# A change to a kernel

A Trainium2 kernel in Tile for eight cores. Each change is traced through the code before it is run; then its result is given, and at the end why.

## The inputs

From the reference program:

~~~python
D_MODEL = 1024
BATCH = 1
SEQ = 512
DEPTH = 2
CTX_LEN = 256
GRID_W = 64
EPS = 1e-6
D_CONV = 512
CONV_WIDTH = 31
GLA_HEADS = 4
GLA_DK = 64
GLA_DV = 128
GLA_QK = GLA_HEADS * GLA_DK
GLA_V = GLA_HEADS * GLA_DV
GLA_RANK = 16
GLA_GATE_NORM = 16.0
GLA_CHUNK = 64
ATT_HEADS = 8
ATT_KV_HEADS = 2
ATT_GROUP = ATT_HEADS // ATT_KV_HEADS
ATT_HD = 64
ATT_Q = ATT_HEADS * ATT_HD
ATT_KV = ATT_KV_HEADS * ATT_HD
ATT_BLOCK = 128
ROPE_AXIS_DIM = ATT_HD // 2
ROPE_THETA = 10000.0
IN_SPLITS = (D_CONV, D_CONV, D_CONV,
             GLA_QK, GLA_QK, GLA_V, GLA_V, GLA_RANK, GLA_RANK,
             ATT_Q, ATT_KV, ATT_KV, ATT_Q,
             D_MODEL, D_MODEL, D_MODEL)
N_IN = sum(IN_SPLITS)
kernel_name = 'hybrid_flow_block'
_drawn_inputs = setup_float32
def setup_float32(seed: int = 0) -> dict:
    key = jax.random.key(0)
    ks = jax.random.split(key, 22)
    def nrm(k, shape, s):
        return jax.random.normal(k, shape, jnp.float32) * s
    return {
        'x': nrm(ks[0], (BATCH, SEQ, D_MODEL), 1.0),
        'c': nrm(ks[1], (BATCH, D_MODEL), 1.0),
        'ctx': nrm(ks[2], (BATCH, CTX_LEN, D_MODEL), 1.0),
        'c_ctx': nrm(ks[3], (D_MODEL,), 1.0),
        'norm_g': 1.0 + nrm(ks[4], (DEPTH, D_MODEL), 0.02),
        'w_mod': nrm(ks[5], (DEPTH, D_MODEL, 3 * D_MODEL), 0.5 * D_MODEL ** -0.5),
        'b_mod': nrm(ks[6], (DEPTH, 3 * D_MODEL), 0.01),
        'w_in': nrm(ks[7], (DEPTH, D_MODEL, N_IN), D_MODEL ** -0.5),
        'b_in': nrm(ks[8], (DEPTH, N_IN), 0.01),
        'conv_dw_w': nrm(ks[9], (DEPTH, CONV_WIDTH, D_CONV), CONV_WIDTH ** -0.5),
        'conv_dw_b': nrm(ks[10], (DEPTH, D_CONV), 0.01),
        'conv_ln_g': 1.0 + nrm(ks[11], (DEPTH, D_CONV), 0.02),
        'conv_ln_b': nrm(ks[12], (DEPTH, D_CONV), 0.01),
        'w_conv_out': nrm(ks[13], (DEPTH, D_CONV, D_MODEL), D_CONV ** -0.5),
        'gla_w_gate': nrm(ks[14], (DEPTH, 2, GLA_RANK, GLA_QK), GLA_RANK ** -0.5),
        'gla_b_gate': nrm(ks[15], (DEPTH, 2, GLA_QK), 0.1),
        'gla_norm_g': 1.0 + nrm(ks[16], (DEPTH, GLA_DV), 0.02),
        'w_gla_out': nrm(ks[17], (DEPTH, GLA_V, D_MODEL), GLA_V ** -0.5),
        'q_norm_g': 1.0 + nrm(ks[18], (DEPTH, ATT_HD), 0.02),
        'k_norm_g': 1.0 + nrm(ks[19], (DEPTH, ATT_HD), 0.02),
        'w_attn_out': nrm(ks[20], (DEPTH, ATT_Q, D_MODEL), ATT_Q ** -0.5),
        'w_out': nrm(ks[21], (DEPTH, D_MODEL, D_MODEL), D_MODEL ** -0.5),
    }
def setup_float32(seed=0):
    import zlib
    import numpy as np
    out = dict(_drawn_inputs(seed))
    spreads = {}
    factors = {'ctx': 2.929,
     'c_ctx': 3.007,
     'norm_g': 8.0,
     'b_mod': 6.623,
     'b_in': 8.0,
     'conv_dw_b': 8.0,
     'conv_ln_g': 8.0,
     'conv_ln_b': 8.0,
     'gla_b_gate': 8.0,
     'gla_norm_g': 8.0,
     'q_norm_g': 8.0,
     'k_norm_g': 8.0}
    for name, (base, spread) in spreads.items():
        noise = np.random.default_rng([zlib.crc32(name.encode()), seed]).standard_normal(out[name].shape)
        drawn = base * np.exp(spread * noise) if base else spread * noise
        out[name] = jnp.asarray(drawn.astype(out[name].dtype))
    for name, factor in factors.items():
        out[name] = (out[name] * factor).astype(out[name].dtype)
    return out
def setup_inputs():
    return {k: jnp.asarray(v).astype(jnp.bfloat16) for k, v in setup_float32(0).items()}
~~~

## The kernel

This version passes the check below. Parts that the changes do not touch are left out, as marked.

~~~python
import ml_dtypes
import numpy as np
import concourse.bass as bass
from concourse import mybir
BF = mybir.dt.bfloat16
FH = mybir.dt.float16
F32 = mybir.dt.float32
ACT = mybir.ActivationFunctionType
OP = mybir.AluOpType
AX = mybir.AxisListType
P = 128
NC_ = 8
D = 1024
KT = 8
TX = 512
TC = 256
T = TX + TC
EPS = 1e-6
GROUPS = [list(range(8))]
C_QK, C_V, C_CONV, C_GATE, C_AG, C_Q, C_K, C_M = 0, 128, 256, 384, 512, 640, 768, 896
NCOL = 1280
R_B = 32
R_QKG, R_GNG, R_LNG, R_LNB, R_DWB = 52, 54, 56, 64, 72
A8 = ("core_a", "core_b", "hbm")
A4 = ("core_a", "core_b")
def input_shard_spec():
    return {
        "w_mod": (None, None, A8),
        "b_mod": (None, A8),
        "conv_dw_w": (None, None, A8),
        "conv_dw_b": (None, A8),
        "gla_w_gate": (None, None, None, A4),
        "gla_b_gate": (None, None, A4),
    }
# ... lines 35 to 58 left out
    sel = np.zeros((P, 2), np.float32)
    sel[0, 0] = sel[2, 0] = sel[1, 1] = sel[3, 1] = 1.0
# ... lines 61 to 63 left out
LNX = "natural_log_exp_and_others"
EXT = "exp_and_others"
def kernel(tc, ins, outs):
# ... lines 67 to 79 left out
    with es:
        cst = es.enter_context(tc.sbuf_pool(name="cst", bufs=1))
        wk = es.enter_context(tc.sbuf_pool(name="wk", bufs=1))
# ... lines 83 to 85 left out
            def __init__(self, e):
                self.e = e
            def __getattr__(self, name):
                f = getattr(self.e, name)
                def g(*a, **k):
                    r = f(*a, **k)
                    return tc.keep_in_program_order(r) if pinned[0] else r
                return g
        V, S, G, TE = Pin(nc.vector), Pin(nc.scalar), Pin(nc.gpsimd), Pin(nc.tensor)
        def preload(name):
            tc.keep_in_program_order(S.preload_act_table_set(name))
        def big(name, dt=F32):
            return ps.tile([P, 1024], dt, name=name, tag="big", bufs=3)
        def sml(name, dt=F32):
            return ps.tile([P, 512 if dt == F32 else 1024], dt, name=name, tag="sml", bufs=2)
        eyeh = cst.tile([P, P], FH, name="eyeh")
        rowt1 = wk.tile([32, P], BF, name="rowt1", tag="rowt1")
# ... lines 103 to 105 left out
        tb = cst.tile([P, bt.shape[1]], BF, name="tb")
        S.dma_start(out=tb[:], in_=bt_d[:, :])
        mF, mB, nmF, nmB, blk, eye = [tb[:, 128 * i:128 * i + 128] for i in range(6)]
        id2 = tb[:, 768:832]
        S.copy(out=eyeh[:], in_=eye)
        wmod = [None, None]
        def load_wmod(l, tag):
            wm = wk.tile([P, KT, 384], BF, name="wm", tag=tag)
            nc.sync.dma_start(out=wm[:], in_=ins["w_mod"][l].rearrange("(k p) n -> p k n", p=P))
            wmod[l] = wm
        load_wmod(0, "gay")
        bmod = wk.tile([1, 2, 384], BF, name="bmod")
        S.dma_start(out=bmod[:], in_=ins["b_mod"][:, :].unsqueeze(0))
        tf1 = cst.tile([P, ft1.shape[1]], F32, name="tf1")
        S.dma_start(out=tf1[:], in_=f1_d[:, :])
        rot, eyef, sel = tf1[:, 0:128], tf1[:, 128:256], tf1[0:4, 256:258]
        xn = wk.tile([P, 6, D], BF, name="xn", tag="h")
        for q_ in range(2):
# ... lines 124 to 127 left out
        SEG_A = ((C_QK, sp * 64 + 3104, 64), (C_QK + 64, kv_ * 64 + 3616, 64), (C_AG, sp * 64 + 3872, 64), (C_AG + 64, None, 32))
        SEG_B = ((C_V, sp * 64 + 2048, 64), (C_V + 64, kv_ * 64 + 3744, 64),
# ... lines 130 to 132 left out
        def load_seg(wt, l, segs):
            for dst, off, w in segs:
                src = src_w[l][:, :, 3072:3104] if off is None else src_w[l][:, :, bass.ds(off, w)]
                nc.sync.dma_start(out=wt[:, :, dst:dst + w], in_=src)
        def hold(ap, src):
            nc.gpsimd.tensor_copy(out=ap, in_=src)
        wt0 = cst.tile([P, KT, NCOL], BF, name="win0", tag="win")
        wins = [wt0]
        tf2 = cst.tile([P, ft2.shape[1]], F32, name="tf2")
        cosT, sinT = tf2[:, 0:512], tf2[:, 512:1024]
        rowa = wk.tile([16, P], BF, name="rowa")
        rowb = wk.tile([P, P], BF, name="rowb")
        G.memset(rowa[:], 0.0)
        G.memset(rowb[:], 0.0)
        wu = cst.tile([33, 2, P], BF, name="wu")
        G.memset(wu[:], 0.0)
        def brow(t_, r, c0, base, step, n, off, w=64):
            if n == 1:
                return G.dma_start(out=t_[r:r + 2, c0:c0 + w], in_=b_in[:, bass.ds(off + base, w)])
            return G.dma_start(out=t_[r:r + 2 * n, c0:c0 + w],
                        in_=b_in[:, base:base + step * n].rearrange("l (s c) -> s l c", s=n)[:, :, bass.ds(off, w)])
        def load_rows_a():
            h, kv = gp // 2, gp // 4
            brow(rowa, 0, 0, 3104, 0, 1, gp * 64)
            brow(rowa, 0, 64, 3616, 128, 2, kv * 64)
            brow(rowa, 4, 0, 3872, 0, 1, gp * 64)
            G.dma_start(out=rowa[4:6, 64:96], in_=b_in[:, 3072:3104])
            for d_ in range(2):
                G.dma_start(out=wu[16 * d_:16 * d_ + 16, :, 64 * d_:64 * d_ + 64], in_=ins["gla_w_gate"][:, d_].rearrange("l r c -> r l c"))
            G.dma_start(out=wu[32:33, :, :].rearrange("o l (d c) -> o l d c", d=2), in_=ins["gla_b_gate"][:, :, :].unsqueeze(0))
            brow(rowa, 2, 0, 2048, 0, 1, gp * 64)
# ... lines 164 to 177 left out
        epsc = cst.tile([P, 3], F32, name="epsc")
# ... lines 179 to 182 left out
        hl = cst.tile([1, 4], BF, name="hl")
# ... lines 184 to 187 left out
        t1 = sml("t1", BF)
        TE.transpose(t1[:, 0:32], rowt1[:, :], eye[0:32, 0:32])
        colA = cst.tile([P, 32], F32, name="colA")
        V.tensor_copy(out=colA[:], in_=t1[:, 0:32])
        cth = wk.tile([P, 16], F32, name="cth")
        V.tensor_scalar(out=cth[:], in0=colA[:, 0:16], scalar1=-80.0, scalar2=None, op0=OP.max)
        S.activation(cth[:], cth[:], ACT.Exp, scale=-1.0)
        V.tensor_scalar(out=cth[:], in0=cth[:], scalar1=1.0, scalar2=None, op0=OP.add)
        V.reciprocal(cth[:], cth[:])
        V.tensor_tensor(out=cth[:], in0=cth[:], in1=colA[:, 0:16], op=OP.mult)
        cs = cst.tile([P, KT, 4], FH, name="cs")
        V.tensor_copy(out=cs[:, :, 0:2], in_=cth[:].rearrange("p (j k) -> p k j", j=2))
        V.tensor_tensor(out=cs[:, :, 2:4], in0=cth[:].rearrange("p (j k) -> p k j", j=2), in1=cs[:, :, 0:2], op=OP.subtract)
        mevs = [None, None]
        def mod_mm(l, alloc=sml):
            pm = alloc("pm")
            for k in range(KT):
                TE.matmul(pm[0:4, 0:384], cs[:, k, :], wmod[l][:, k, :], start=(k == 0), stop=False)
            TE.matmul(pm[0:4, 0:384], hl[:], bmod[:, l, :], start=False, stop=True)
            return pm
        def mod_send(l, tags, pm):
            mine = wk.tile([4, 2, 384], FH, name="mmine", tag="mmine")
            (S.copy if l else V.tensor_copy)(out=mine[:, 0, :], in_=pm[0:4, 0:384])
            V.tensor_tensor(out=mine[:, 1, :], in0=pm[0:4, 0:384], in1=mine[:, 0, :], op=OP.subtract)
            every = [wk.tile([4, NC_, 384], FH, name=f"mevery{a_}", tag=tags[a_]) for a_ in range(2)]
            with tc.collective(replica_groups=GROUPS, shared_outs=[t_[:] for t_ in every], sems=2) as cc:
                incs = [cc.remote_dma_broadcast_einops(every[a_][:], mine[:, a_, :], remote_sem=cc.sems[a_], repeat="R p f -> S p R f") for a_ in range(2)]
                for a_ in range(2):
                    cc.wait_inc(cc.sems[a_], incs[a_], acquire=[every[a_][:]])
            mevs[l] = every
            return mine
        def mod_cols(l, g0, g1, name):
            ev = mevs[l]
            pc = sml("pc")
            for g in range(g0, g1):
                for a_ in range(2):
                    TE.matmul(pc[:, 2 * g:2 * g + 2], ev[a_][:, g // 3, (g % 3) * P:(g % 3) * P + P], sel16[:], start=(a_ == 0), stop=(a_ == 1))
            m = cst.tile([P, g1 - g0, 2], F32, name=f"{name}{l}")
            V.tensor_copy(out=m[:].rearrange("p a b -> p (a b)"), in_=pc[:, 2 * g0:2 * g1])
            return m
        def mod_scale(l, m):
            A = cst.tile([P, KT, 2], F32, name=f"modA{l}")
            V.tensor_scalar(out=A[:], in0=m[:, 8:16, :], scalar1=1.0, scalar2=None, op0=OP.add)
            V.tensor_tensor(out=A[:], in0=A[:], in1=colA[:, 16 + 8 * l:24 + 8 * l].unsqueeze(2).to_broadcast([P, KT, 2]), op=OP.mult)
            return A
        def mod_recv(l):
            m = mod_cols(l, 0, 16, "mod")
            return m, mod_scale(l, m)
        def mod_gate_row():
            ev = mevs[1]
            gb = cst.tile([64, D], FH, name="gateb")
            selx = cst.tile([4, 64], FH, name="selx")
            V.tensor_copy(out=selx[:], in_=sel[:, 0:1].to_broadcast([4, 64]))
            pg = big("pg")
            for c0, c1, r, f in ((0, 256, 5, 128), (256, 512, 6, 0), (512, 640, 6, 256), (640, 1024, 7, 0)):
                for a_ in range(2):
                    TE.matmul(pg[0:64, c0:c1], selx[:], ev[a_][:, r, f:f + c1 - c0], start=(a_ == 0), stop=(a_ == 1))
            S.activation(gb[:], pg[0:64, :], ACT.Copy, scale=0.5)
            return gb
        sel16 = cst.tile([4, 2], FH, name="sel16")
        V.tensor_copy(out=sel16[:], in_=sel)
        ss = wk.tile([P, 6], F32, name="ss")
        sqa = wk.tile([P, D], F32, name="sqa", tag="pe")
        sqv = wk.tile([P, D], F32, name="sqv", tag="pay")
        def sumsq(n):
            if n % 2:
                S.activation(sqa[:], xn[:, n, :], ACT.Square, accum_out=ss[:, n:n + 1])
            else:
                V.scalar_tensor_tensor(out=sqv[:], in0=xn[:, n, :], scalar=1.0, in1=xn[:, n, :], op0=OP.mult, op1=OP.mult, accum_out=ss[:, n:n + 1])
        sumsq(0)
        sumsq(1)
        mine0 = mod_send(0, ("he0", "he1"), mod_mm(0))
        wcols = wt0[0:4, 0, :].rearrange("p (s c) -> p s c", c=64)[:, :, 0:1]
        G.tensor_copy(out=wcols, in_=mine0[0:4, 1, 0:20].unsqueeze(2))
        G.tensor_copy(out=tf2[0:4, 0:1], in_=mine0[0:4, 1, 0:1])
        load_seg(wt0, 0, SEG_A)
# ... lines 264 to 269 left out
        xT = wk.tile([P, KT, T], BF, name="xT", tag="xT")
        def xpose(src, idn, k, dt):
            tp = big("tp", dt) if k % 2 == 0 else sml("tp", dt)
            for n in range(6):
                TE.transpose(tp[:, n * P:(n + 1) * P], src[:, n, k * P:(k + 1) * P], idn)
            return tp
        def xT_k(k):
            tp = xpose(xn, eye, k, BF)
            (V.tensor_copy if k % 2 else S.copy)(out=xT[:, k, :], in_=tp[:, 0:T])
        xT_k(0)
        xT_k(1)
        lnr = wk.tile([P, 6], F32, name="lnr")
        S.activation(lnr[:], ss[:], ACT.Ln, bias=eps_c, scale=1.0 / D)
        rr = wk.tile([P, 6], F32, name="rr")
        S.activation(rr[:], lnr[:], ACT.Exp, scale=-0.5)
        xT_k(2)
        xr = wk.tile([P, 6, D], FH, name="xr", tag="xr")
# ... lines 287 to 296 left out
        h = wk.tile([P, KT, T], FH, name="h", tag="h")
        whi = wk.tile([P, 2, KT, P], FH, name="whi", tag="pay")
        wlo = wk.tile([P, 2, KT, P], FH, name="wlo", tag="pe")
# ... lines 300 to 307 left out
        rh = wk.tile([P, 2, 6], FH, name="rh")
        V.tensor_copy(out=rh[:, 0, :], in_=rr[:])
        V.tensor_tensor(out=rh[:, 1, :], in0=rr[:], in1=rh[:, 0, :], op=OP.subtract)
        t2 = sml("t2", BF)
        TE.transpose(t2[:, 0:16], rowa[:, :], eye[0:16, 0:16])
        cola = cst.tile([P, 16], F32, name="cola")
        V.tensor_copy(out=cola[:], in_=t2[:, 0:16])
        w32s = [wk.tile([P, KT, P], F32, name="w32", tag=("gay", "he0")[j]) for j in range(2)]
# ... lines 316 to 318 left out
        shl = wk.tile([P, KT, 4], FH, name="shl")
        V.tensor_copy(out=shl[:, :, 0:2], in_=m0[:, 0:8, :])
        V.tensor_tensor(out=shl[:, :, 2:4], in0=m0[:, 0:8, :], in1=shl[:, :, 0:2], op=OP.subtract)
        ones16 = cst.tile([P, P], FH, name="ones16")
        onesb = cst.tile([P, P], BF, name="onesb")
        o512 = cst.tile([P, P], FH, name="o512")
        o512b = cst.tile([P, P], BF, name="o512b")
        o128b = cst.tile([P, P], BF, name="o128b")
        lrt = cst.tile([33, T], FH, name="lrt")
# ... lines 328 to 330 left out
        for a_ in range(2):
            dg = wk.tile([P, 6, P], FH, name="dg", tag=("A7", "A3")[a_])
            G.tensor_tensor(out=dg[:], in0=eyeh[:].unsqueeze(1).to_broadcast([P, 6, P]), in1=rh[:, a_, :].unsqueeze(2).to_broadcast([P, 6, P]), op=OP.mult)
            dgs.append(dg)
        vblk = cst.tile([P, 6, 2, 64], BF, name="vblk")
        G.memset(vblk[:], 0.0)
        av = cst.tile([P, 6, P], FH, name="av")
        G.memset(av[:, :, 64:128], 1.0)
        kA = cst.tile([65, T], FH, name="kA")
        G.memset(kA[64:65, :], 1.0)
        U = cst.tile([P, 544 + 288], FH, name="U")
        G.memset(U[:], 0.0)
        m65 = cst.tile([P, 6, 65], FH, name="m65")
        G.memset(m65[:], 0.0)
        sb = cst.tile([P, 12, 64], BF, name="sb")
        G.memset(sb[:], 0.0)
        taps = cst.tile([P, 2, 16], F32, name="taps")
# ... lines 348 to 350 left out
        col = cst.tile([P, P], F32, name="col")
        colh = cst.tile([P, P], F32, name="colh")
        dgws = [cst.tile([P, 16, 64], BF, name=f"dgw{l}") for l in range(2)]
        xres = [cst.tile([P, 4, 96], F32, name=f"xres{b}") for b in range(2)]
        def columns():
            t3 = sml("t3", BF)
            TE.transpose(t3[:, 0:P], rowb[:, :], eye)
            V.tensor_copy(out=col[:], in_=t3[:, 0:P])
            V.tensor_scalar(out=colh[:], in0=col[:], scalar1=0.5, scalar2=None, op0=OP.mult)
            V.tensor_copy(out=col[64:128, R_B + 4:R_B + 8], in_=col[0:64, R_B + 4:R_B + 8])
            for l in range(2):
                lo = 64 * l
                V.tensor_copy(out=taps[0:64, l, :], in_=col[lo:lo + 64, 0:31:2])
                V.tensor_copy(out=taps[64:128, l, 0:15], in_=col[lo:lo + 64, 1:30:2])
        def late_consts():
            for l in range(2):
                G.tensor_tensor(out=dgws[l][:], in0=id2.unsqueeze(1).to_broadcast([P, 16, 64]),
                                in1=taps[:, l, :].unsqueeze(2).to_broadcast([P, 16, 64]), op=OP.mult)
            for b in range(2):
                G.tensor_copy(out=xres[b][:, :, 0:64], in_=xT[:, 4 * b:4 * b + 4, bass.ds(gp * 64, 64)])
                G.tensor_copy(out=xres[b][:, :, 64:96], in_=xT[:, 4 * b:4 * b + 4, bass.ds(gp * 32 + TX, 32)])
        def load_wout(l, after=None):
            r = {}
            for nme in ("w_attn_out", "w_gla_out", "w_conv_out"):
                t_ = cst.tile([P, 4, D], BF, name=nme, tag=nme)
                if after is not None:
                    hold(t_[0:4, 0, 0:1], after)
                nc.sync.dma_start(out=t_[:], in_=ins[nme][l].rearrange("(k p) n -> p k n", p=P))
                r[nme] = t_
            t_ = cst.tile([P, KT, D], BF, name="w_out", tag="w_out")
            if after is not None:
                hold(t_[0:4, 0, 0:1], after)
            nc.sync.dma_start(out=t_[:], in_=ins["w_out"][l].rearrange("(k p) n -> p k n", p=P))
            r["w_out"] = t_
            return r
        wouts = load_wout(0, A0[0:4, 0, 0:1])
        gateb_ = [None]
        def layer(l, hsrc, xres, wo, gate2):
            last = l == 1
            wt = wins[l]
            nt = 64 if last else 96
            TQ = TX if last else T
            nq = TQ // P
            def hs(k, ctx):
                if l == 0:
                    return hsrc[:, k, TX:T] if ctx else hsrc[:, k, 0:TX]
                he_ = hsrc[k // 4]
                return he_[:, :, k % 4, 64:96] if ctx else he_[:, :, k % 4, 0:64]
            def bcol(g, lo=0, hi=P):
                return col[lo:hi, R_B + 2 * g + l:R_B + 2 * g + l + 1]
            def bcolh(g, lo=0, hi=P):
                return colh[lo:hi, R_B + 2 * g + l:R_B + 2 * g + l + 1]
            def acol(g, lo=0, hi=P):
                return cola[lo:hi, 2 * g + l:2 * g + l + 1]
            def proj(c0, n, full, name, alloc=big):
                pt = alloc(name)
                for k in range(KT):
                    w = wt[:, k, c0:c0 + n]
                    TE.matmul(pt[0:n, 0:TX], w, hs(k, 0), start=(k == 0), stop=(k == KT - 1))
                    if full:
                        TE.matmul(pt[0:n, TX:T], w, hs(k, 1), start=(k == 0), stop=(k == KT - 1))
                return pt
            def v8(ap):
                return ap.rearrange("p (s t) -> p s t", s=NC_)
            def emit2(fn, j, dst):
                fn(dst[:, :, j, 0:64], 0, TX)
                if not last:
                    fn(dst[:, :, j, 64:96], TX, T)
            def exchange(d3, s3):
                with tc.collective(replica_groups=GROUPS, shared_outs=[d3], sems=1) as cc:
                    (recv,) = cc.sems
                    inc = cc.remote_dma_broadcast_einops(d3, s3, remote_sem=recv, rearrange="R p S f -> S p R f")
                    cc.wait_inc(recv, inc, acquire=[d3])
            PT_TAG = "xT"
            if last:
                xnat = wk.tile([64, D], F32, name="xnat", tag="h")
                for hh in range(2):
                    pt_ = sml("pt_")
                    for k in range(4):
                        TE.transpose(pt_[0:64, k * P:(k + 1) * P], xres[hh][:, k, 0:64], eyef)
                    S.copy(out=xnat[:, 512 * hh:512 * hh + 512], in_=pt_[0:64, :])
            pa = proj(C_AG, 96, True, "pa")
            V.tensor_scalar(out=lrt[0:32, :], in0=pa[64:96, 0:T], scalar1=acol(2, 64, 96), scalar2=None, op0=OP.add)
            if l == 0:
                for j in range(2):
                    V.tensor_tensor(out=wlo[:, j], in0=w32s[j][:], in1=whi[:, j], op=OP.subtract)
            qk = wk.tile([P, T], F32, name="qk", tag="A1")
            gqk = wk.tile([P, 1], F32, name="gqk")
            agx = wk.tile([64, T], FH, name="agx", tag="agx")
            vT = wk.tile([P, T], FH, name="vT", tag="aB")
            gv = wk.tile([P, 6, 64], FH, name="gv")
            def values():
                pv = proj(C_V, P, True, "pv")
                S.activation(vT[:], pv[:, 0:T], ACT.Identity, bias=acol(1))
            def values_t():
                pvt = sml("pvt", FH)
                for n in range(6):
                    TE.transpose(pvt[:, n * P:(n + 1) * P], vT[:, n * P:(n + 1) * P], eyeh[:])
                pvv = pvt[:, 0:T].rearrange("p (n c) -> p n c", c=P)
                V.tensor_copy(out=gv[:], in_=pvv[:, :, 0:64])
                V.tensor_copy(out=av[:, :, 0:64], in_=pvv[:, :, 64:128])
                G.tensor_copy(out=vblk[0:64, :, 0, :], in_=gv[0:64, :, :])
                G.tensor_copy(out=vblk[64:128, :, 1, :], in_=gv[64:128, :, :])
            l1 = wk.tile([P, 6, P], FH, name="l1", tag="A6")
            mn = wk.tile([P, 6, P], FH, name="mn", tag="A5")
            def zgate():
                pz = big("pz")
                for n in range(6):
                    TE.matmul(pz[:, n * P:(n + 1) * P], lrt[:, n * P:(n + 1) * P], wu[:, l, :], start=True, stop=True)
                la = wk.tile([P, T], F32, name="la", tag="A4")
                S.activation(la[:], pz[:, 0:T], ACT.Abs)
                S.activation(la[:], la[:], ACT.Exp, scale=-1.0)
                S.activation(l1[:].rearrange("p n c -> p (n c)"), la[:], ACT.Ln, bias=one_c)
                V.tensor_scalar(out=mn[:].rearrange("p n c -> p (n c)"), in0=pz[:, 0:T], scalar1=0.0, scalar2=None, op0=OP.min)
            V.tensor_scalar(out=agx[:, 0:TQ], in0=pa[0:64, 0:TQ], scalar1=acol(2, 0, 64), scalar2=0.5, op0=OP.add, op1=OP.mult)
            sq = wk.tile([P, T], FH, name="sq", tag="sq")
            if l == 0:
# ... lines 468 to 476 left out
                Rb = wk.tile([P, T], F32, name="Rb", tag="A8")
                S.copy(out=Rb[:], in_=prb[:, 0:T])
                bq0 = wk.tile([P, 2], F32, name="bq0")
                V.tensor_scalar(out=bq0[:], in0=pb[:, 0:2], scalar1=acol(0), scalar2=None, op0=OP.add)
                bq = wk.tile([P, 2], F32, name="bq")
# ... lines 482 to 508 left out
            rs = wk.tile([P, T], F32, name="rs", tag="A7")
# ... lines 510 to 518 left out
            qn = wk.tile([P, T], F32, name="qn", tag="A4")
            V.scalar_tensor_tensor(out=qn[:], in0=qk[:], scalar=gqk[:, 0:1], in1=rs[:], op0=OP.mult, op1=OP.mult)
            qc = wk.tile([P, TX], F32, name="qc", tag="A8")
            G.tensor_tensor(out=qc[:], in0=qn[:, 0:TX], in1=cosT, op=OP.mult)
            E2 = wk.tile([P, T], F32, name="E2", tag="A3")
            E1 = wk.tile([P, T], F32, name="E1", tag="A2")
            dec = wk.tile([P, 12], F32, name="dec")
# ... lines 526 to 529 left out
            decs = wk.tile([P, 12], F32, name="decs")
# ... lines 531 to 533 left out
            kin = wk.tile([P, T], BF, name="kin", tag="kin")
            V.scalar_tensor_tensor(out=kin[:], in0=pk[:, 0:T], scalar=bcol(3), in1=E2[:], op0=OP.add, op1=OP.mult)
            def half(name):
                return sml(name) if last else big(name)
            preload(EXT)
            pc = proj(C_CONV, P, not last, "pc", half)
            agt = wk.tile([64, T], FH, name="agt", tag="agt")
            sg = wk.tile([64, T], FH, name="sg", tag="A7")
# ... lines 542 to 555 left out
            qin = wk.tile([P, T], BF, name="qin", tag="qin")
            V.scalar_tensor_tensor(out=qin[:, 0:TQ], in0=pq[:, 0:TQ], scalar=bcol(2), in1=E1[:, 0:TQ], op0=OP.add, op1=OP.mult)
            rsn = wk.tile([P, TX], F32, name="rsn", tag="A6")
            V.tensor_tensor(out=rsn[:], in0=pr[:, 0:TX], in1=sinT, op=OP.mult)
            V.tensor_tensor(out=qn[:, 0:TX], in0=qc[:], in1=rsn[:], op=OP.add)
            qA = wk.tile([65, T], FH, name="qA", tag="qA")
            V.tensor_copy(out=qA[0:64, 0:TQ], in_=qn[0:64, 0:TQ])
            S.copy(out=kA[0:64, :], in_=qn[64:128, :])
            kT = wk.tile([P, 6, P], BF, name="kT", tag="kT")
            V.tensor_copy(out=kT[:].rearrange("p n c -> p (n c)"), in_=ptk[:, 0:T])
            pgt = proj(C_GATE, P, not last, "pgt", half)
            gth = wk.tile([P, T], FH, name="gth", tag="A7")
            S.activation(gth[:, 0:TQ], pgt[:, 0:TQ], ACT.Tanh, scale=0.5, bias=bcolh(1))
            if l == 0:
                q2 = wk.tile([P, T], FH, name="q2", tag="q2")
                k2 = wk.tile([P, T], FH, name="k2", tag="k2")
                kh = wk.tile([P, T], FH, name="kh", tag="aF")
# ... lines 573 to 577 left out
            gx = wk.tile([P, T], FH, name="gx", tag="A8")
# ... lines 579 to 586 left out
            y = wk.tile([P, 12, 64], F32, name="y", tag="A5")
            def chain(s):
                if s == 0:
                    V.tensor_copy(out=y[:, 1, :], in_=pcn[:, 0:64])
                else:
                    V.scalar_tensor_tensor(out=y[:, s + 1, :], in0=y[:, s, :], scalar=decs[:, s - 1:s], in1=pcn[:, s * 64:(s + 1) * 64], op0=OP.mult, op1=OP.add)
            gay = wk.tile([P, NC_, 5, nt], FH, name="gay", tag="gay")
            mx = wk.tile([P, 6], F32, name="mx")
            pns = {}
            def score_n(n):
                pn = big("pn")
                if n < 4:
                    TE.matmul(pn[:, 0:TX], qA[0:64, n * P:(n + 1) * P], kA[0:64, 0:TX], start=True, stop=True)
                TE.matmul(pn[:, TX:T], qA[0:64, n * P:(n + 1) * P], kA[0:64, TX:T], start=True, stop=True)
                pns[n] = pn
            def rowmax(n):
                V.tensor_reduce(out=mx[:, n:n + 1], in_=pns[n][:, (0 if n < 4 else TX):T], axis=AX.X, op=OP.max)
            def merge_gate(j):
                pm_ = proj(C_M + j * P, P, not last, "pm_", half)
                emit2(lambda o, a, b: S.activation(o, v8(pm_[:, a:b]), ACT.Tanh, scale=0.5, bias=bcolh(4 + j)), 1 + j, gay)
# ... lines 607 to 632 left out
            aF = wk.tile([P, 6, P], FH, name="aF", tag="aF")
            aB = wk.tile([P, 6, P], FH, name="aB", tag="aB")
# ... lines 635 to 642 left out
            for n in range(nq):
                TE.matmul(pmr[0:65, n * P:(n + 1) * P], m65[:, n, :], eye, start=True, stop=True)
            V.tensor_copy(out=qA[64:65, 0:TQ], in_=pmr[64:65, 0:TQ])
            V.scalar_tensor_tensor(out=agx[:, 0:TQ], in0=agt[:, 0:TQ], scalar=1.0, in1=agx[:, 0:TQ], op0=OP.add, op1=OP.mult)
            preload(LNX)
            pcv = half("pcv")
            for off, c0, c1 in ((0, 0, TX), (544, TX, T)):
                if c0 >= TQ:
                    continue
                for mm in range(16):
                    TE.matmul(pcv[0:64, c0:c1], dgws[l][:, mm, :], U[:, off + 2 * mm:off + 2 * mm + c1 - c0], start=(mm == 0), stop=(mm == 15))
            emit2(lambda o, a, b: V.tensor_scalar(out=o[0:64], in0=v8(pcv[0:64, a:b]), scalar1=col[0:64, R_DWB + l:R_DWB + l + 1], scalar2=None, op0=OP.add), 4, gay)
            po = half("po")
            for n in range(nq):
                c = n * P
                TE.matmul(po[0:64, c:c + P], gv[:, n, :], aF[:, n, :], start=True, stop=False)
                TE.matmul(po[0:64, c:c + P], gv[:, n, :], aB[:, n, :], start=False, stop=False)
                for q_ in range(2):
                    TE.matmul(po[0:64, c + 64 * q_:c + 64 * q_ + 64], sb[:, 2 * n + q_, :], qin[:, c + 64 * q_:c + 64 * q_ + 64], start=False, stop=(q_ == 1))
            emit2(lambda o, a, b: S.activation(o[64:128], v8(po[0:64, a:b]), ACT.Copy, scale=1.0 / 16), 4, gay)
            ge = wk.tile([P, NC_, 5, nt], FH, name="ge", tag="xr")
            exchange(ge[:].rearrange("p r a t -> p r (a t)"), gay[:].rearrange("p s a t -> p s (a t)"))
            PT = wk.tile([P, 6, T], FH, name="PT", tag="xT")
            pO = big("pO")
            kts = (4, 5, 0, 1, 2, 3)
            def pv_(i):
                kt = kts[i]
                if i < 2 and not last:
                    TE.matmul(pO[:, TX:T], av[:, kt, :], PT[:, kt, TX:T], start=(i == 0), stop=(i == 1))
                TE.matmul(pO[:, 0:TX], av[:, kt, :], PT[:, kt, 0:TX], start=(i == 0), stop=(i == 5))
            for i, kt in enumerate(kts):
                pS = big("pS") if (not last or kt % 2) else sml("pS1")
                nn = T if (kt >= 4 and not last) else TX
                for c0, c1 in ((0, TX), (TX, T)):
                    if c0 >= nn:
                        continue
                    TE.matmul(pS[:, c0:c1], kA[:, kt * P:(kt + 1) * P], qA[:, c0:c1], start=True, stop=(l == 1))
                    if l == 0:
                        TE.matmul(pS[:, c0:c1], k2[:, kt * P:(kt + 1) * P], q2[:, c0:c1], start=False, stop=True)
                S.activation(PT[:, kt, 0:nn], pS[:, 0:nn], ACT.Exp)
                if i >= 2:
                    pv_(i - 2)
            pv_(4)
            pv_(5)
            nW = 4 * nt
            oT = wk.tile([P, 4, nt], FH, name="oT", tag="aB")
            gG = wk.tile([P, 4, nt], FH, name="gG", tag="kT")
            gA = wk.tile([P, 4, nt], FH, name="gA", tag="kst")
            for r in range(2):
                V.tensor_copy(out=oT[64 * r:64 * r + 64], in_=ge[64:128, r::2, 4, :])
            osq = wk.tile([P, 4, nt], BF, name="osq", tag="kh")
            S.activation(osq[:], oT[:], ACT.Square)
            for r in range(2):
                V.tensor_copy(out=gG[64 * r:64 * r + 64], in_=ge[64:128, r::2, 0, :])
                V.tensor_copy(out=gA[64 * r:64 * r + 64], in_=ge[0:64, r::2, 0, :])
            pmu = sml("pmu")
            for R in range(8):
                TE.matmul(pmu[:, 0:nt], o512[0:64, :], ge[0:64, R, 4, :], start=(R == 0), stop=(R == 7))
            mu = wk.tile([P, nt], F32, name="mu", tag="mu")
            S.copy(out=mu[:], in_=pmu[:, 0:nt])
            prm = sml("prm")
            TE.matmul(prm[:, 0:nW], o128b[:], osq[:].rearrange("p k t -> p (k t)"), start=True, stop=True)
            ors = wk.tile([P, 4, nt], F32, name="ors", tag="A3")
            orsf = ors[:].rearrange("p k t -> p (k t)")
            S.activation(orsf, prm[:, 0:nW], ACT.Ln, bias=eps_c, scale=256.0)
            S.activation(orsf, orsf, ACT.Exp, scale=-0.5)
            if l == 0:
                load_wmod(1, "h")
                pm1 = mod_mm(1, big)
            cd = wk.tile([P, 4, nt], F32, name="cd", tag="kin")
            for r in range(2):
                G.tensor_tensor(out=cd[64 * r:64 * r + 64], in0=ge[0:64, r::2, 4, :], in1=mu[0:64].unsqueeze(1).to_broadcast([64, 4, nt]), op=OP.subtract)
            csq = wk.tile([P, 4, nt], BF, name="csq", tag="sq")
            S.activation(csq[:], cd[:], ACT.Square)
            pvr = sml("pvr")
            for k in range(4):
                TE.matmul(pvr[:, 0:nt], o512b[:], csq[:, k, :], start=(k == 0), stop=(k == 3))
            crs = wk.tile([P, nt], F32, name="crs", tag="crs")
            S.activation(crs[:], pvr[:, 0:nt], ACT.Ln, bias=eps_c)
            S.activation(crs[:], crs[:], ACT.Exp, scale=-0.5)
            rc = wk.tile([64, T], FH, name="rc", tag="A5")
            with nc.allow_low_precision("softmax denominators lie in [1, 768]"):
                V.reciprocal(rc[:, 0:TQ], pO[64:128, 0:TQ])
            V.tensor_tensor(out=agx[:, 0:TQ], in0=agx[:, 0:TQ], in1=rc[:, 0:TQ], op=OP.mult)
            pay = wk.tile([64, NC_, nt], FH, name="pay", tag="pay")
            V.tensor_tensor(out=pay[:, :, 0:64], in0=v8(pO[0:64, 0:TX]), in1=v8(agx[:, 0:TX]), op=OP.mult)
            if not last:
                V.tensor_tensor(out=pay[:, :, 64:96], in0=v8(pO[0:64, TX:T]), in1=v8(agx[:, TX:T]), op=OP.mult)
            pe = wk.tile([64, NC_, nt], FH, name="pe", tag="pe")
            exchange(pe[:], pay[:])
            V.scalar_tensor_tensor(out=ors[:], in0=oT[:], scalar=16.0, in1=ors[:], op0=OP.mult, op1=OP.mult)
            gT = wk.tile([P, 4, nt], FH, name="gT", tag="aF")
            V.scalar_tensor_tensor(out=gT[:], in0=ors[:], scalar=col[:, R_GNG + l:R_GNG + l + 1], in1=gG[:], op0=OP.mult, op1=OP.mult)
            V.tensor_tensor(out=cd[:], in0=cd[:], in1=crs[:].unsqueeze(1).to_broadcast([P, 4, nt]), op=OP.mult)
            for k in range(4):
                S.activation(cd[:, k, :], cd[:, k, :], ACT.Identity, scale=col[:, R_LNG + 4 * l + k:R_LNG + 4 * l + k + 1],
                             bias=col[:, R_LNB + 4 * l + k:R_LNB + 4 * l + k + 1])
            if l == 0:
                mod_send(1, ("gay", "xT"), pm1)
                wt1 = cst.tile([P, KT, NCOL], BF, name="win1", tag="win")
                wins.append(wt1)
                hold(wt1[0:4, 0, :].rearrange("p (s c) -> p s c", c=64)[:, :, 0:1], pe[0:4, 0, 0:20].unsqueeze(2))
                load_seg(wt1, 1, SEG_A)
                load_seg(wt1, 1, SEG_B)
            aT = wk.tile([P, 4, nt], FH, name="aT", tag="qA")
            for r in range(2):
                V.tensor_copy(out=aT[64 * r:64 * r + 64], in_=pe[:, r::2, :])
            cth_ = wk.tile([P, 4, nt], F32, name="cth_", tag="qin")
            V.tensor_scalar(out=cth_[:], in0=cd[:], scalar1=-43.0, scalar2=None, op0=OP.max)
            S.activation(cth_[:], cth_[:], ACT.Exp, scale=-1.0)
            S.activation(cth_[:], cth_[:], ACT.Ln, bias=one_c)
            S.activation(cth_[:], cth_[:], ACT.Exp, scale=-1.0)
            def branch(src, wn, name):
                r_ = []
                for b in range(2):
                    py = big(name)[:, 0:4 * nt].rearrange("p (q t) -> p q t", q=4)
                    for q_ in range(4):
                        for k in range(4):
                            TE.matmul(py[:, q_, :], wo[wn][:, k, (4 * b + q_) * P:(4 * b + q_ + 1) * P], src[:, k, :], start=(k == 0), stop=(k == 3))
                    r_.append(py)
                return r_
            def geh(slot, b):
                return ge[:, 4 * b:4 * b + 4, slot, :]
            def merge(dst, slot, src):
                for b in range(2):
                    V.scalar_tensor_tensor(out=dst[b][:], in0=geh(slot, b), scalar=1.0, in1=src[b], op0=OP.add, op1=OP.mult)
            def pair(name, tags, dt=FH):
                return [wk.tile([P, 4, nt], dt, name=f"{name}{b}", tag=tags[b]) for b in range(2)]
            accg = pair("accg", ("A4", "A6"))
            merge(accg, 2, branch(gT, "w_gla_out", "pyg"))
            V.tensor_tensor(out=cd[:], in0=cd[:], in1=gA[:], op=OP.mult)
            cT = wk.tile([P, 4, nt], FH, name="cT", tag="agx2")
            V.tensor_tensor(out=cT[:], in0=cd[:], in1=cth_[:], op=OP.mult)
            acca = pair("acca", ("A8", "q2"))
            merge(acca, 3, branch(aT, "w_attn_out", "pya"))
            for b in range(2):
                V.tensor_tensor(out=accg[b][:], in0=accg[b][:], in1=acca[b][:], op=OP.add)
            accc = pair("accc", ("k2", "A7"))
            mT = pair("mT", ("mTa", "mTb"))
            pyc = branch(cT, "w_conv_out", "pyc")
            for b in range(2):
                V.scalar_tensor_tensor(out=accc[b][:], in0=geh(1, b), scalar=1.0, in1=pyc[b], op0=OP.add, op1=OP.mult)
                V.tensor_tensor(out=mT[b][:], in0=accg[b][:], in1=accc[b][:], op=OP.add)
            if last:
                fins = [wk.tile([64, 512], BF, name=f"fin{hh}", tag=f"fin{hh}") for hh in range(2)]
                alls = [cst.tile([64, NC_, 512], BF, name=f"alls{hh}", tag=("win", "w_conv_out")[hh]) for hh in range(2)]
                with tc.collective(replica_groups=GROUPS, shared_outs=[a_[:] for a_ in alls], sems=2) as cc:
                    incs = []
                    for hh in range(2):
                        pf = sml("pf")
                        for k in range(8):
                            TE.matmul(pf[0:64, :], mT[k // 4][:, k % 4, :], wo["w_out"][:, k, hh * 512:hh * 512 + 512], start=(k == 0), stop=(k == 7))
                        tf_ = wk.tile([64, 512], F32, name="tf_", tag=("A2", "A3")[hh])
                        V.tensor_tensor(out=tf_[:], in0=pf[0:64, :], in1=gateb_[0][:, hh * 512:hh * 512 + 512], op=OP.mult)
                        V.tensor_tensor(out=fins[hh][:], in0=tf_[:], in1=xnat[:, hh * 512:hh * 512 + 512], op=OP.add)
                        incs.append(cc.remote_dma_broadcast_einops(alls[hh][:], fins[hh][:], remote_sem=cc.sems[hh], repeat="R p f -> S p R f"))
                    for hh in range(2):
                        cc.wait_inc(cc.sems[hh], incs[hh], acquire=[alls[hh][:]])
                for hh in range(2):
                    nc.sync.dma_start(out=out[0].rearrange("(r p) d -> p r d", p=64)[:, :, hh * 512:hh * 512 + 512], in_=alls[hh][:])
                return None
            gatx = pair("gatx", ("A1", "A2"), F32)
            for b in range(2):
                for c0, c1, j in ((0, 64, 0), (64, 96, 1)):
                    G.tensor_scalar(out=gatx[b][:, :, c0:c1], in0=gate2[:, 4 * b:4 * b + 4, j:j + 1].to_broadcast([P, 4, c1 - c0]), scalar1=0.5, scalar2=None, op0=OP.mult)
            m1, A1 = mod_recv(1)
            aem = wk.tile([P, 4, 4, nt], F32, name="aem", tag="h")
            AE = [aem[:, b] for b in range(2)]
            ME = [aem[:, 2 + b] for b in range(2)]
            for b in range(2):
                for src_, dst_ in ((A1, AE), (m1, ME)):
                    for c0, c1, j in ((0, 64, 0), (64, 96, 1)):
                        G.tensor_copy(out=dst_[b][:, :, c0:c1], in_=src_[:, 4 * b:4 * b + 4, j:j + 1].to_broadcast([P, 4, c1 - c0]))
            x2 = xres
            x2q = pair("x2q", ("sq", "kh"), BF)
            xa = pair("xa", ("A5", "A3"), F32)
            pst = sml("pst")
            for b in range(2):
                px = big("px")[:, 0:4 * nt].rearrange("p (q t) -> p q t", q=4)
                for q_ in range(4):
                    for k in range(8):
                        TE.matmul(px[:, q_, :], wo["w_out"][:, k, (4 * b + q_) * P:(4 * b + q_ + 1) * P], mT[k // 4][:, k % 4, :], start=(k == 0), stop=(k == 7))
                V.tensor_tensor(out=gatx[b][:], in0=px, in1=gatx[b][:], op=OP.mult)
                V.tensor_tensor(out=x2[b][:], in0=gatx[b][:], in1=xres[b][:], op=OP.add)
                S.activation(x2q[b][:], x2[b][:], ACT.Square)
            for b in range(2):
                V.tensor_tensor(out=xa[b][:], in0=x2[b][:], in1=AE[b][:], op=OP.mult)
            for k in range(8):
                TE.matmul(pst[:, 0:nt], onesb[:], x2q[k // 4][:, k % 4, :], start=(k == 0), stop=(k == 7))
            r2 = wk.tile([P, nt], F32, name="r2")
            S.activation(r2[:], pst[:, 0:nt], ACT.Ln, bias=eps_c, scale=1.0 / D)
            S.activation(r2[:], r2[:], ACT.Exp, scale=-0.5)
            hm = pair("hm", ("hm0", "hm1"))
            he = [wk.tile([P, NC_, 4, nt], FH, name=f"he{b}", tag=f"he{b}") for b in range(2)]
            d3 = [t_[:].rearrange("p r k t -> p r (k t)") for t_ in he]
            with tc.collective(replica_groups=GROUPS, shared_outs=d3, sems=2) as cc:
                incs = []
                for b in range(2):
                    V.tensor_tensor(out=xa[b][:], in0=xa[b][:], in1=r2[:].unsqueeze(1).to_broadcast([P, 4, nt]), op=OP.mult)
                    V.tensor_tensor(out=hm[b][:], in0=xa[b][:], in1=ME[b][:], op=OP.add)
                    incs.append(cc.remote_dma_broadcast_einops(d3[b], hm[b][:].rearrange("p k t -> p (k t)"), remote_sem=cc.sems[b], repeat="R p f -> S p R f"))
                for b in range(2):
                    cc.wait_inc(cc.sems[b], incs[b], acquire=[d3[b]])
            gateb_[0] = mod_gate_row()
            return x2, he
        x2, h2 = layer(0, h, xres, wouts, g0)
        wouts1 = load_wout(1, h2[1][0:4, 0, 0, 0:1])
        layer(1, h2, x2, wouts1, None)
~~~

## The check

Each version is built for the chip and then run in the instruction-level simulator with its race detector on. The run must end, and the outputs must be finite and agree with the reference within bounds. A version can fail by a data race, a semaphore race, a deadlock, NaN or inf, wrong values, a read of memory that it has not written, or a refusal by the build. The simulator fills memory that was never written with NaN and refuses most reads of bytes that still belong to an earlier tile. Tile gives a tile its slot at its first write; tiles of one tag take their slots in the order in which the code first writes them, while other ready work may be reordered; a deadlock over slots is found when the kernel is built.

## Change 1, to the kernel above

~~~diff
--- before.py
+++ after.py
@@ -236,14 +236,14 @@
         def mod_gate_row():
             ev = mevs[1]
             gb = cst.tile([64, D], FH, name="gateb")
-            selx = cst.tile([4, 64], FH, name="selx")
-            V.tensor_copy(out=selx[:], in_=sel[:, 0:1].to_broadcast([4, 64]))
             pg = big("pg")
             for c0, c1, r, f in ((0, 256, 5, 128), (256, 512, 6, 0), (512, 640, 6, 256), (640, 1024, 7, 0)):
                 for a_ in range(2):
                     TE.matmul(pg[0:64, c0:c1], selx[:], ev[a_][:, r, f:f + c1 - c0], start=(a_ == 0), stop=(a_ == 1))
             S.activation(gb[:], pg[0:64, :], ACT.Copy, scale=0.5)
             return gb
+        selx = cst.tile([4, 64], FH, name="selx")
+        G.tensor_copy(out=selx[:], in_=sel[:, 0:1].to_broadcast([4, 64]))
         sel16 = cst.tile([4, 2], FH, name="sel16")
         V.tensor_copy(out=sel16[:], in_=sel)
         ss = wk.tile([P, 6], F32, name="ss")
@@ -385,6 +385,7 @@
             return r
         wouts = load_wout(0, A0[0:4, 0, 0:1])
         gateb_ = [None]
+        xnat_ = []
         def layer(l, hsrc, xres, wo, gate2):
             last = l == 1
             wt = wins[l]
@@ -422,13 +423,6 @@
                     inc = cc.remote_dma_broadcast_einops(d3, s3, remote_sem=recv, rearrange="R p S f -> S p R f")
                     cc.wait_inc(recv, inc, acquire=[d3])
             PT_TAG = "xT"
-            if last:
-                xnat = wk.tile([64, D], F32, name="xnat", tag="h")
-                for hh in range(2):
-                    pt_ = sml("pt_")
-                    for k in range(4):
-                        TE.transpose(pt_[0:64, k * P:(k + 1) * P], xres[hh][:, k, 0:64], eyef)
-                    S.copy(out=xnat[:, 512 * hh:512 * hh + 512], in_=pt_[0:64, :])
             pa = proj(C_AG, 96, True, "pa")
             V.tensor_scalar(out=lrt[0:32, :], in0=pa[64:96, 0:T], scalar1=acol(2, 64, 96), scalar2=None, op0=OP.add)
             if l == 0:
@@ -670,6 +664,15 @@
                 if i < 2 and not last:
                     TE.matmul(pO[:, TX:T], av[:, kt, :], PT[:, kt, TX:T], start=(i == 0), stop=(i == 1))
                 TE.matmul(pO[:, 0:TX], av[:, kt, :], PT[:, kt, 0:TX], start=(i == 0), stop=(i == 5))
+            rc = wk.tile([64, T], F32, name="rc", tag="A5")
+            rch = wk.tile([64, T], FH, name="rch", tag="A8")
+            pay = wk.tile([64, NC_, nt], FH, name="pay", tag="pay")
+            def recip(c0, c1):
+                S.activation(rc[:, c0:c1], pO[64:128, c0:c1], ACT.Ln)
+                S.activation(rch[:, c0:c1], rc[:, c0:c1], ACT.Exp, scale=-1.0)
+            def payload(c0, c1, t0, t1):
+                V.tensor_tensor(out=agx[:, c0:c1], in0=agx[:, c0:c1], in1=rch[:, c0:c1], op=OP.mult)
+                V.tensor_tensor(out=pay[:, :, t0:t1], in0=v8(pO[0:64, c0:c1]), in1=v8(agx[:, c0:c1]), op=OP.mult)
             for i, kt in enumerate(kts):
                 pS = big("pS") if (not last or kt % 2) else sml("pS1")
                 nn = T if (kt >= 4 and not last) else TX
@@ -682,6 +685,8 @@
                 S.activation(PT[:, kt, 0:nn], pS[:, 0:nn], ACT.Exp)
                 if i >= 2:
                     pv_(i - 2)
+                if i == 3 and not last:
+                    recip(TX, T)
             pv_(4)
             pv_(5)
             nW = 4 * nt
@@ -690,8 +695,11 @@
             gA = wk.tile([P, 4, nt], FH, name="gA", tag="kst")
             for r in range(2):
                 V.tensor_copy(out=oT[64 * r:64 * r + 64], in_=ge[64:128, r::2, 4, :])
+            if not last:
+                payload(TX, T, 64, 96)
             osq = wk.tile([P, 4, nt], BF, name="osq", tag="kh")
             S.activation(osq[:], oT[:], ACT.Square)
+            recip(0, TX)
             for r in range(2):
                 V.tensor_copy(out=gG[64 * r:64 * r + 64], in_=ge[64:128, r::2, 0, :])
                 V.tensor_copy(out=gA[64 * r:64 * r + 64], in_=ge[0:64, r::2, 0, :])
@@ -699,7 +707,7 @@
             for R in range(8):
                 TE.matmul(pmu[:, 0:nt], o512[0:64, :], ge[0:64, R, 4, :], start=(R == 0), stop=(R == 7))
             mu = wk.tile([P, nt], F32, name="mu", tag="mu")
-            S.copy(out=mu[:], in_=pmu[:, 0:nt])
+            V.tensor_copy(out=mu[:], in_=pmu[:, 0:nt])
             prm = sml("prm")
             TE.matmul(prm[:, 0:nW], o128b[:], osq[:].rearrange("p k t -> p (k t)"), start=True, stop=True)
             ors = wk.tile([P, 4, nt], F32, name="ors", tag="A3")
@@ -711,7 +719,7 @@
                 pm1 = mod_mm(1, big)
             cd = wk.tile([P, 4, nt], F32, name="cd", tag="kin")
             for r in range(2):
-                G.tensor_tensor(out=cd[64 * r:64 * r + 64], in0=ge[0:64, r::2, 4, :], in1=mu[0:64].unsqueeze(1).to_broadcast([64, 4, nt]), op=OP.subtract)
+                (V, G)[r].tensor_tensor(out=cd[64 * r:64 * r + 64], in0=ge[0:64, r::2, 4, :], in1=mu[0:64].unsqueeze(1).to_broadcast([64, 4, nt]), op=OP.subtract)
             csq = wk.tile([P, 4, nt], BF, name="csq", tag="sq")
             S.activation(csq[:], cd[:], ACT.Square)
             pvr = sml("pvr")
@@ -720,14 +728,7 @@
             crs = wk.tile([P, nt], F32, name="crs", tag="crs")
             S.activation(crs[:], pvr[:, 0:nt], ACT.Ln, bias=eps_c)
             S.activation(crs[:], crs[:], ACT.Exp, scale=-0.5)
-            rc = wk.tile([64, T], FH, name="rc", tag="A5")
-            with nc.allow_low_precision("softmax denominators lie in [1, 768]"):
-                V.reciprocal(rc[:, 0:TQ], pO[64:128, 0:TQ])
-            V.tensor_tensor(out=agx[:, 0:TQ], in0=agx[:, 0:TQ], in1=rc[:, 0:TQ], op=OP.mult)
-            pay = wk.tile([64, NC_, nt], FH, name="pay", tag="pay")
-            V.tensor_tensor(out=pay[:, :, 0:64], in0=v8(pO[0:64, 0:TX]), in1=v8(agx[:, 0:TX]), op=OP.mult)
-            if not last:
-                V.tensor_tensor(out=pay[:, :, 64:96], in0=v8(pO[0:64, TX:T]), in1=v8(agx[:, TX:T]), op=OP.mult)
+            payload(0, TX, 0, 64)
             pe = wk.tile([64, NC_, nt], FH, name="pe", tag="pe")
             exchange(pe[:], pay[:])
             V.scalar_tensor_tensor(out=ors[:], in0=oT[:], scalar=16.0, in1=ors[:], op0=OP.mult, op1=OP.mult)
@@ -735,8 +736,11 @@
             V.scalar_tensor_tensor(out=gT[:], in0=ors[:], scalar=col[:, R_GNG + l:R_GNG + l + 1], in1=gG[:], op0=OP.mult, op1=OP.mult)
             V.tensor_tensor(out=cd[:], in0=cd[:], in1=crs[:].unsqueeze(1).to_broadcast([P, 4, nt]), op=OP.mult)
             for k in range(4):
-                S.activation(cd[:, k, :], cd[:, k, :], ACT.Identity, scale=col[:, R_LNG + 4 * l + k:R_LNG + 4 * l + k + 1],
-                             bias=col[:, R_LNB + 4 * l + k:R_LNB + 4 * l + k + 1])
+                lg, lb = (col[:, r_ + 4 * l + k:r_ + 4 * l + k + 1] for r_ in (R_LNG, R_LNB))
+                if k < 2:
+                    V.tensor_scalar(out=cd[:, k, :], in0=cd[:, k, :], scalar1=lg, scalar2=lb, op0=OP.mult, op1=OP.add)
+                else:
+                    S.activation(cd[:, k, :], cd[:, k, :], ACT.Identity, scale=lg, bias=lb)
             if l == 0:
                 mod_send(1, ("gay", "xT"), pm1)
                 wt1 = cst.tile([P, KT, NCOL], BF, name="win1", tag="win")
@@ -794,7 +798,7 @@
                             TE.matmul(pf[0:64, :], mT[k // 4][:, k % 4, :], wo["w_out"][:, k, hh * 512:hh * 512 + 512], start=(k == 0), stop=(k == 7))
                         tf_ = wk.tile([64, 512], F32, name="tf_", tag=("A2", "A3")[hh])
                         V.tensor_tensor(out=tf_[:], in0=pf[0:64, :], in1=gateb_[0][:, hh * 512:hh * 512 + 512], op=OP.mult)
-                        V.tensor_tensor(out=fins[hh][:], in0=tf_[:], in1=xnat[:, hh * 512:hh * 512 + 512], op=OP.add)
+                        V.tensor_tensor(out=fins[hh][:], in0=tf_[:], in1=xnat_[0][:, hh * 512:hh * 512 + 512], op=OP.add)
                         incs.append(cc.remote_dma_broadcast_einops(alls[hh][:], fins[hh][:], remote_sem=cc.sems[hh], repeat="R p f -> S p R f"))
                     for hh in range(2):
                         cc.wait_inc(cc.sems[hh], incs[hh], acquire=[alls[hh][:]])
@@ -806,7 +810,7 @@
                 for c0, c1, j in ((0, 64, 0), (64, 96, 1)):
                     G.tensor_scalar(out=gatx[b][:, :, c0:c1], in0=gate2[:, 4 * b:4 * b + 4, j:j + 1].to_broadcast([P, 4, c1 - c0]), scalar1=0.5, scalar2=None, op0=OP.mult)
             m1, A1 = mod_recv(1)
-            aem = wk.tile([P, 4, 4, nt], F32, name="aem", tag="h")
+            aem = wk.tile([P, 4, 4, nt], F32, name="aem", tag="aem")
             AE = [aem[:, b] for b in range(2)]
             ME = [aem[:, 2 + b] for b in range(2)]
             for b in range(2):
@@ -819,9 +823,10 @@
             pst = sml("pst")
             for b in range(2):
                 px = big("px")[:, 0:4 * nt].rearrange("p (q t) -> p q t", q=4)
-                for q_ in range(4):
-                    for k in range(8):
-                        TE.matmul(px[:, q_, :], wo["w_out"][:, k, (4 * b + q_) * P:(4 * b + q_ + 1) * P], mT[k // 4][:, k % 4, :], start=(k == 0), stop=(k == 7))
+                for k4 in range(2) if b == 0 else (None,):
+                    for q_ in range(4):
+                        for k in range(8) if k4 is None else range(4 * k4, 4 * k4 + 4):
+                            TE.matmul(px[:, q_, :], wo["w_out"][:, k, (4 * b + q_) * P:(4 * b + q_ + 1) * P], mT[k // 4][:, k % 4, :], start=(k == 0), stop=(k == 7))
                 V.tensor_tensor(out=gatx[b][:], in0=px, in1=gatx[b][:], op=OP.mult)
                 V.tensor_tensor(out=x2[b][:], in0=gatx[b][:], in1=xres[b][:], op=OP.add)
                 S.activation(x2q[b][:], x2[b][:], ACT.Square)
@@ -832,6 +837,14 @@
             r2 = wk.tile([P, nt], F32, name="r2")
             S.activation(r2[:], pst[:, 0:nt], ACT.Ln, bias=eps_c, scale=1.0 / D)
             S.activation(r2[:], r2[:], ACT.Exp, scale=-0.5)
+            gateb_[0] = mod_gate_row()
+            xnat = wk.tile([64, D], F32, name="xnat", tag="h2x")
+            for hh in range(2):
+                pt_ = sml("pt_")
+                for k in range(4):
+                    TE.transpose(pt_[0:64, k * P:(k + 1) * P], x2[hh][:, k, 0:64], eyef)
+                S.copy(out=xnat[:, 512 * hh:512 * hh + 512], in_=pt_[0:64, :])
+            xnat_.append(xnat)
             hm = pair("hm", ("hm0", "hm1"))
             he = [wk.tile([P, NC_, 4, nt], FH, name=f"he{b}", tag=f"he{b}") for b in range(2)]
             d3 = [t_[:].rearrange("p r k t -> p r (k t)") for t_ in he]
@@ -843,7 +856,6 @@
                     incs.append(cc.remote_dma_broadcast_einops(d3[b], hm[b][:].rearrange("p k t -> p (k t)"), remote_sem=cc.sems[b], repeat="R p f -> S p R f"))
                 for b in range(2):
                     cc.wait_inc(cc.sems[b], incs[b], acquire=[d3[b]])
-            gateb_[0] = mod_gate_row()
             return x2, he
         x2, h2 = layer(0, h, xres, wouts, g0)
         wouts1 = load_wout(1, h2[1][0:4, 0, 0, 0:1])
~~~

### Trace

1. The hunks, in order.
   - `selx` moves out of `mod_gate_row` to startup and is now written by GpSimd.
   - `xnat_ = []` is added, and the `xnat` block leaves layer 1's start.
   - `rc` (now F32, tag A5), `rch` (FH, A8) and `pay` are created before the score loop, with `recip` and `payload` reading PSUM `pO`.
   - `recip(TX, T)` runs at `i == 3`. `payload(TX, T, 64, 96)`, `recip(0, TX)` and `payload(0, TX, 0, 64)` follow, and the old reciprocal block goes.
   - The copy of `mu` moves to VectorE, and the `cd` subtract splits over V and G.
   - The `cd` affine for k < 2 goes to VectorE.
   - `fins` reads `xnat_[0]`.
   - `aem` takes tag "aem".
   - The px loop for b = 0 splits k into two halves outside q_.
   - `mod_gate_row()` and `xnat` (tag "h2x") are placed before `hm`.

2. `selx`: does its first read have a writer? `G.tensor_copy(out=selx[:], in_=sel[:, 0:1].to_broadcast([4, 64]))` runs at startup from `tf1`, which a DMA fills. Both operands are in SBUF, which GpSimd may touch. The closure reads the name much later, so it is bound by then.

3. `recip` at i = 3, layer 0. The order of kts is 4, 5, 0, 1, 2, 3. At i = 2 `pv_(0)` issues, and at i = 3 `pv_(1)` issues with `stop=(i == 1)` on `pO[:, TX:T]`. The context denominators are therefore complete in program order before `recip(TX, T)`, and Tile orders the ACT read after that matmul. Does the read collide with later `pv_` writes? `pO` is 4096 bytes: columns 0:512 fill its first bank and 512:768 lie in the second. Later `pv_` calls write only `pO[:, 0:TX]`, so the banks differ.

4. Values of `recip`. The Ln reads 64 rows whose `av` columns are 1.0, so it sees sums that the removed message put in [1, 768]. Exp of minus that lies between 1/768 and 1, which fp16 holds. `preload(LNX)` precedes the loop and that set has both functions, as the Trainium skill's ScalarE page lists. `recip(0, TX)` follows `pv_(5)`. The pieces cover 0:768 in layer 0 and 0:512 in layer 1, exactly what `payload` reads.

5. Slots of `rc`, `rch` and `pay`. A5 runs `mn`, `y`, `rc`, `xa0`; A8 runs `Rb`, `qc`, `gx`, `rch`, `acca0`. The first writes come in that order. The last reads of `y` and `gx` are in left-out lines, but `sb` and `gay` are consumed by the `po` matmuls and the exchange before the loop. `rc` is 768·4 = 3072 bytes, like `y`. The removed block took no explicit wait with it; its reads of `pO` and `agx` survive in `recip` and `payload`.

6. `mu` on V: a PSUM input and an SBUF output are legal for VectorE. The `cd` subtract on V for r = 0 has inputs `ge[0:64]` and `mu[0:64]`, both starting in quadrant 0. The affine on V uses two F32 [P, 1] scalars of one dtype, in place over the same addresses. These close.

7. `xnat` and the gate row. In layer 0, `xnat` reads `x2[hh]` after it is written, transposes into `sml`, and is appended; layer 1 reads `xnat_[0]`, whose tag "h2x" has no other tenant. `pst` is read by the `r2` Ln before the second `pt_` needs its slot. `pg` follows the two px tiles in `big`, and px is consumed by VectorE. `mevs[1]` was sent earlier. Each `pg` column group finishes both its matmuls before the next group opens, so a later clear does no harm there.

8. Space. Tag "aem" adds 4·4·96·4 = 6144 bytes and "h2x" adds 4096, while "h" stays at 12288 because of `xn`. Growth is 10240 bytes. Adding up the printed tiles gives roughly 205 KiB before the change and 215 KiB after it, against the approximately 208 KiB that the Trainium skill's SBUF page calls usable. Several tiles and table widths are left out, so neither total can be completed, and the builder's exact limit is not printed. This stays open as a build risk.

9. The px loop. For b = 0 `for k4 in range(2) if b == 0 else (None,)` gives k4 = 0, 1. `px` is `big("px")[:, 0:4 * nt]` viewed as four q_ of 96 columns. That is 384 fp32 columns, 1536 bytes, all inside one 2 KiB bank; all 128 output partitions are written.
   - k4 = 0, q_ = 0: k = 0 carries `start`, then k = 1, 2, 3 add. Columns 0:96 hold half a sum, with bits set.
   - k4 = 0, q_ = 1: k = 0 carries `start` again. Does that touch columns 0:96?

10. The Trainium skill's PSUM page says that a first matmul clears the written bits over the whole 2 KiB bank in the quadrants it writes, not only over its own columns, and leaves the data. So q_ = 1's start clears the bits of columns 0:96. q_ = 2 then clears 0:192 of what was set, and q_ = 3 clears 0:288. After k4 = 0 only columns 288:384 have their bits set.

11. k4 = 1: k runs 4 to 7 with `start=(k == 0)` false throughout.
    - q_ = 0, k = 4: the bits are clear, so the matmul overwrites columns 0:96 and sets them; k = 5, 6, 7 add. The result is the sum over k = 4..7 only.
    - q_ = 1 and q_ = 2: the same loss.
    - q_ = 3: its bits survived, so k = 4 adds and the full eight-term sum is right.

    Could an ordering rescue it? Matmuls complete in program order on TensorE, so this is the sequence on every schedule. No engine zeroes the bank or restores the lost half.

12. For b = 1, k4 is `None`, so each q_ runs k = 0..7 before the next start, as in the old code. Only b = 0 is hit.

13. Consequence: three of the four 128-feature blocks in `px` for b = 0 lack the contribution of `mT[0]`. `gatx[0]` multiplies that, `x2[0]` takes it into the residual, and `pst`, `he` and `xnat` carry it to the output. All values are finite and all memory was written; on the chip, by the Trainium skill's PSUM page, nothing raises an error and only a comparison against a reference catches it.

14. Weighing. The lost partial sums in steps 9 to 11 follow on every schedule. The space question of step 8 would be met earlier, at the build, but rests on unseen tiles and an approximate limit. No race, stale read or slot cycle was found. The forecast is a run that ends with finite output that misses the reference, with a refusal for space as the rival.

Verdict before the run: it gives wrong values (chance of passing: 4 in 100).

### Result

The version was refused by the build.

~~~text
ValueError: Not enough space for pool "wk" with 126.375 kb per partition, max_allocated=0 in MemoryType.SB. There was 118.25 kb per partition left
Pool allocated at kernel.py:97
~~~

## Why change 1 failed

Another version passed the same check. Against the failing version:

~~~diff
--- before.py
+++ after.py
@@ -810,7 +810,9 @@
                 for c0, c1, j in ((0, 64, 0), (64, 96, 1)):
                     G.tensor_scalar(out=gatx[b][:, :, c0:c1], in0=gate2[:, 4 * b:4 * b + 4, j:j + 1].to_broadcast([P, 4, c1 - c0]), scalar1=0.5, scalar2=None, op0=OP.mult)
             m1, A1 = mod_recv(1)
-            aem = wk.tile([P, 4, 4, nt], F32, name="aem", tag="aem")
+            hx = wk.tile([P, 16 * nt + D], F32, name="hx", tag="h")
+            aem = hx[:, 0:16 * nt].rearrange("p (a k t) -> p a k t", a=4, k=4)
+            xnat = hx[0:64, 16 * nt:]
             AE = [aem[:, b] for b in range(2)]
             ME = [aem[:, 2 + b] for b in range(2)]
             for b in range(2):
@@ -826,7 +828,7 @@
                 for k4 in range(2) if b == 0 else (None,):
                     for q_ in range(4):
                         for k in range(8) if k4 is None else range(4 * k4, 4 * k4 + 4):
-                            TE.matmul(px[:, q_, :], wo["w_out"][:, k, (4 * b + q_) * P:(4 * b + q_ + 1) * P], mT[k // 4][:, k % 4, :], start=(k == 0), stop=(k == 7))
+                            TE.matmul(px[:, q_, :], wo["w_out"][:, k, (4 * b + q_) * P:(4 * b + q_ + 1) * P], mT[k // 4][:, k % 4, :], start=(k == 0 and (q_ == 0 or k4 is None)), stop=(k == 7 and (q_ == 3 or k4 is None)))
                 V.tensor_tensor(out=gatx[b][:], in0=px, in1=gatx[b][:], op=OP.mult)
                 V.tensor_tensor(out=x2[b][:], in0=gatx[b][:], in1=xres[b][:], op=OP.add)
                 S.activation(x2q[b][:], x2[b][:], ACT.Square)
@@ -838,7 +840,6 @@
             S.activation(r2[:], pst[:, 0:nt], ACT.Ln, bias=eps_c, scale=1.0 / D)
             S.activation(r2[:], r2[:], ACT.Exp, scale=-0.5)
             gateb_[0] = mod_gate_row()
-            xnat = wk.tile([64, D], F32, name="xnat", tag="h2x")
             for hh in range(2):
                 pt_ = sml("pt_")
                 for k in range(4):
~~~

The message reports space: pool `wk` needs 126.375 kb per partition and 118.25 is left, so it is 8.125 too large.

Change 1 gives two tiles tags of their own:
- `aem` goes from tag "h" to "aem": 4·4·96·4 = 6144 bytes.
- `xnat` goes from tag "h" to "h2x": 1024·4 = 4096 bytes.

That adds 10240 bytes, or 10 kb. Tag "h" does not shrink, because `xn` (6·1024·2) and `h` (8·768·2) each need 12288 bytes there. `rc` and `rch` cost nothing: A5 already holds `y` and A8 `Rb`, at 3072 bytes each. Without the two tags `wk` is 116.375 kb, which fits with 1.875 to spare; with them it is over.

The rule is Tile's: tiles of one tag share slots sized to the largest, and each new tag adds its own. The limit comes from the message.

The repair puts both in one tile `hx` of tag "h": (16·96 + 1024)·4 = 10240 bytes, under 12288. `aem` and `xnat` become disjoint views of it. This is a cure: the pool returns to 116.375 kb. The passing kernel was protected because both tiles used "h".

On a chip. The build refuses this version, so no program exists and nothing reaches a chip.

The trace in hindsight. Step 8 found the growth of 10240 bytes and named the risk, but left it open: "neither total can be completed". Step 14 ranked wrong values above it.

A complete total was not needed. Unseen tiles can only add, so a lower bound from printed tiles settles it. With each tile rounded up to 32 bytes, the printed `wk` tags sum to 129408 bytes, exactly the message's 126.375 kb. The printed `cst` tiles come to about 89 KiB more. Together that passes the Trainium skill's approximate 208 KiB by several KiB. Step 8's own rough figures, 205 and 215, already said so.

Steps 9 to 12 are sound by the Trainium skill's PSUM rule on the zero region, but the build stopped first, so that second fault was not run. The passing version does not have it: for b = 0 its `start=(k == 0 and (q_ == 0 or k4 is None))` clears the bank's bits once, so later column groups overwrite first and then add.

To carry over. When a change gives a tile a new tag in a single-buffer pool, add the full size of that tag and check whether the old tag shrinks. Sum the printed tags as a lower bound, and if that already exceeds the space, forecast a refusal before any run-time fault.
